# A change to a kernel

A Trainium2 kernel in raw Bass. Each change is traced through the code before it is run; then its result is given, and at the end why.

## The inputs

From the reference program:

~~~python
D_MODEL = 1024
BATCH = 1
SEQ = 512
DEPTH = 2
DEC_BATCH = 1
DEC_SEQ = 64
PAST_LEN = 256
CHUNK = 64
WINDOW = 128
WIN_CHUNKS = WINDOW // CHUNK
HEAD_DIM = 64
N_Q_HEADS = 8
N_KV_HEADS = 2
Q_PER_KV = N_Q_HEADS // N_KV_HEADS
ATT_WIDTH = N_Q_HEADS * HEAD_DIM
KV_WIDTH = N_KV_HEADS * HEAD_DIM
ROPE_THETA = 10000.0
GM_GROUPS = 4
GM_CH = 128
GM_WIDTH = GM_GROUPS * GM_CH
GM_CHUNK = 128
D_MIX = ATT_WIDTH + GM_WIDTH
D_IN = ATT_WIDTH + 2 * KV_WIDTH + 2 * GM_WIDTH
N_EXPERTS = 16
N_EXPERT_GROUPS = 4
EXPERTS_PER_GROUP = N_EXPERTS // N_EXPERT_GROUPS
TOP_K = 2
D_EXPERT = 512
ALPHA = (2 * DEPTH) ** 0.25
BETA = (8 * DEPTH) ** -0.25
LN_EPS = 1e-5
NEG_INF = -1e30
kernel_name = "hymba_swa_sink_gmlp_grouped_moe_stream_step"
_drawn_inputs = setup_inputs
def setup_inputs(seed: int = 0) -> dict:
    key = jax.random.key(seed)
    ks = jax.random.split(key, 24)
    f32 = jnp.float32
    n = lambda k, s: jax.random.normal(k, s, f32)
    cache_len = min(WINDOW, PAST_LEN)
    col_scale = jnp.concatenate([
        jnp.ones((ATT_WIDTH + KV_WIDTH,), f32), jnp.full((KV_WIDTH,), BETA, f32),
        jnp.full((GM_WIDTH,), BETA, f32), jnp.ones((GM_WIDTH,), f32)])
    return {
        "x_prompt": n(ks[0], (BATCH, SEQ, D_MODEL)),
        "x_sample": n(ks[1], (DEC_BATCH, DEC_SEQ, D_MODEL)),
        "cache_k": n(ks[2], (DEPTH, DEC_BATCH, cache_len, N_KV_HEADS, HEAD_DIM)),
        "cache_v": n(ks[3], (DEPTH, DEC_BATCH, cache_len, N_KV_HEADS, HEAD_DIM)),
        "w_in": n(ks[4], (DEPTH, D_MODEL, D_IN)) * (D_MODEL ** -0.5) * col_scale,
        "sinks": 0.5 * n(ks[5], (DEPTH, N_Q_HEADS)),
        "gm_ln_g": 1.0 + 0.02 * n(ks[6], (DEPTH, GM_GROUPS, GM_CH)),
        "gm_ln_b": 0.02 * n(ks[7], (DEPTH, GM_GROUPS, GM_CH)),
        "gm_ws": n(ks[8], (DEPTH, GM_GROUPS, GM_CHUNK, GM_CHUNK)) * (0.5 * GM_CHUNK ** -0.5),
        "gm_bs": 1.0 + 0.1 * n(ks[9], (DEPTH, GM_GROUPS, GM_CHUNK)),
        "out_norm_a": 1.0 + 0.02 * n(ks[10], (DEPTH, ATT_WIDTH)),
        "out_norm_b": 1.0 + 0.02 * n(ks[11], (DEPTH, GM_WIDTH)),
        "w_o": n(ks[12], (DEPTH, D_MIX, D_MODEL)) * (D_MIX ** -0.5) * BETA,
        "ln1_g": 1.0 + 0.02 * n(ks[13], (DEPTH, D_MODEL)),
        "ln1_b": 0.02 * n(ks[14], (DEPTH, D_MODEL)),
        "w_router": n(ks[15], (D_MODEL, N_EXPERTS)) * (D_MODEL ** -0.5),
        "router_bias": 0.01 * n(ks[16], (N_EXPERTS,)),
        "w_gate": n(ks[17], (DEPTH, N_EXPERTS, D_MODEL, D_EXPERT)) * (D_MODEL ** -0.5),
        "w_up": n(ks[18], (DEPTH, N_EXPERTS, D_MODEL, D_EXPERT)) * (D_MODEL ** -0.5) * BETA,
        "w_down": n(ks[19], (DEPTH, N_EXPERTS, D_EXPERT, D_MODEL)) * (D_EXPERT ** -0.5) * BETA,
        "ln2_g": 1.0 + 0.02 * n(ks[20], (DEPTH, D_MODEL)),
        "ln2_b": 0.02 * n(ks[21], (DEPTH, D_MODEL)),
    }
def setup_inputs(seed=0):
    import zlib
    import numpy as np
    out = dict(_drawn_inputs(seed))
    spreads = {}
    factors = {'sinks': 8.0, 'gm_ln_g': 7.362, 'gm_ln_b': 7.668, 'out_norm_a': 5.17, 'out_norm_b': 11.878}
    for name, (base, spread) in spreads.items():
        noise = np.random.default_rng([zlib.crc32(name.encode()), seed]).standard_normal(out[name].shape)
        drawn = base * np.exp(spread * noise) if base else spread * noise
        out[name] = __import__('jax').numpy.asarray(drawn.astype(out[name].dtype))
    for name, factor in factors.items():
        out[name] = (out[name] * factor).astype(out[name].dtype)
    return out
~~~

## The kernel

This version passes the check below. Parts that the changes do not touch are left out, as marked.

~~~python
from contextlib import ExitStack
import numpy as np
import concourse.bass as bass
from concourse import mybir
F32 = mybir.dt.float32
F32R = mybir.dt.float32r
I32 = mybir.dt.int32
BF16 = mybir.dt.bfloat16
U32 = mybir.dt.uint32
ALU = mybir.AluOpType
ACT = mybir.ActivationFunctionType
AX = mybir.AxisListType.X
P = 128
D = 1024
KT_N = D // P
SEQ, DEC, PAST = 512, 64, 256
DEPTH = 2
NT = 5
ROWS = NT * P
HALF = 512
NE = 16
# ... lines 22 to 38 left out
RB = 4
# ... lines 40 to 43 left out
def fill_plan():
    count = dict.fromkeys("ABCDEFGH", 0)
    at = {}
    def fill(name, bank):
        at[name] = (bank, count[bank], 0)
        count[bank] += 1
    for t in range(NT):
        for h in range(2):
            fill(("xt", t, h), "EF"[h])
# ... lines 53 to 89 stand in the diff
    for t in range(NT):
        for c in range(2):
            fill(("wo", c, t), "AB"[c])
        for h in range(2):
            fill(("rt", t, h), "CD"[h])
        fill(("logit", t), "H")
        fill(("turned logit", t), "H")
    fill("rank", "H")
    fill("index", "H")
    for name, bank in ((("xe", 0), "E"), (("xe", 1), "F"), ("gate", "A"), ("up", "B"), ("down0", "C"),
                       ("down1", "D"), ("ht", "G")):
        at[name] = (bank, count[bank], 2)
        count[bank] += NE
    return at, count
def build(nc, x_prompt, x_sample, cache_k, cache_v, w_in, sinks, gm_ln_g, gm_ln_b, gm_ws, gm_bs,
# ... lines 105 to 107 left out
    FILL, NFILL = fill_plan()
    ctx = ExitStack()
    with ctx:
# ... lines 111 to 114 left out
        def over(base, name, shape, dt=F32, at=0):
            return nc.alloc_sbuf_tensor_at(name, shape, dt, offset=base + at)
        x = sb("x", [P, NT, D])
        base_r = nc.sbuf_base
        raw = sb("raw", [P, RB, 4, HALF])
        w_hi = sb("w_hi", [P, RB, 4, HALF], F32R)
        w_lo = sb("w_lo", [P, RB, 4, HALF], F32R)
        base_t = nc.sbuf_base
        arena_t = sb("arena_t", [P, 2 * KT_N * ROWS])
        base_m = nc.sbuf_base
        arena_m = sb("arena_m", [P, NT * (3 * HALF + 256)])
        table = sb("table", [P, 4, HALF])
        rope = sb("rope", [P, NT, 2, 64])
        ident = sb("ident", [P, P])[:, :]
        small = sb("small", [P, 420])
        ints = sb("ints", [P, 2 * NT, 2], I32)
        wrt = sb("wrt", [P, KT_N, NE])
        ws = sb("ws", [P, 4, P])
        cache = sb("cache", [P, 2, P])
# ... lines 134 to 149 stand in the diff
        q = over(base_m, "q", [P, NT, HALF])
        u = over(base_m, "u", [P, NT, HALF], at=QB)
        gv = over(base_m, "gv", [P, NT, HALF], at=2 * QB)
# ... lines 153 to 159 stand in the diff
        rows = over(base_m, "rows", [P, 2, D])
        expert_out = over(base_m, "expert_out", [P, 2, D], at=QB)
        act_gate = over(base_m, "act_gate", [P, 2, HALF], at=2 * QB)
        hidden = over(base_m, "hidden", [P, 2, HALF], at=2 * QB + 8 * HALF)
        y_rows = over(base_m, "y_rows", [P, YB, 2, D])
        before, ones, iota = consts[:, 0:P], consts[:, P:2 * P], consts[:, 2 * P:3 * P]
        c0 = 3 * P
# ... lines 167 to 169 left out
        at = [0]
        def sm(*shape):
            n = int(np.prod(shape))
            at[0] += n
            v = small[:, at[0] - n:at[0]]
# ... lines 175 to 189 left out
        def rcols(k, n, name):
            return over(base_m, name, [P, n], at=3 * QB + 320 * k)
# ... lines 192 to 210 left out
        bank = {b: ctx.enter_context(nc.psum_tensor("bank" + b, [P, HALF], F32)) for b in "ABCDEFGH"}
        filled = {b: sem("filled" + b) for b in "ABCDEFGH"}
        freed = {b: sem("freed" + b) for b in "ABCDEFGH"}
        raw_in = [sem(f"raw_in{i}") for i in range(RB)]
        hi_done = sem("hi_done")
        lo_done = sem("lo_done")
# ... lines 217 to 219 left out
        held_pool, held_act, held_dve, held_pe, held_sp = (sem("held_" + n) for n in ("pool", "act", "dve", "pe", "sp"))
# ... lines 221 to 226 left out
        hi_k, hi_q, tril_done = sem("hi_k"), sem("hi_q"), sem("tril_done")
# ... lines 228 to 251 left out
        def nth(name, l, i=0, c=0):
            b, base, stride = FILL[name]
            return l * NFILL[b] + (i * stride if stride else 0) + (base + c + 1)
        def wait_filled(eng, name, l, i=0, c=0):
            eng.wait_ge(filled[FILL[name][0]], nth(name, l, i, c))
        def wait_free(eng, name, l, i=0, c=0):
            eng.wait_ge(freed[FILL[name][0]], nth(name, l, i, c))
        def wait_read(eng, name, l, i=0, c=0):
            eng.wait_ge(freed[FILL[name][0]], nth(name, l, i, c) + 1)
        def bank_of(name):
            return bank[FILL[name][0]]
        def done(ins, name):
            ins.then_inc(filled[FILL[name][0]], 1)
        def read(ins, name):
            ins.then_inc(freed[FILL[name][0]], 1)
        def y_count(l, t):
            return 16 * ((NT + YB - 1 - t % YB) // YB * l + (t // YB + 1))
        def unit_no(l, s, i=0):
            return l * UNITS + s + i * BODY_UNITS
# ... lines 271 to 274 left out
        def wait_slot(act, l, s):
# ... lines 276 to 280 left out
            else:
                wait_filled(act, ("proj", old // 2, NT - 1) if old < UNITS_PROJ else ("wo", (old - UNITS_PROJ) // 2, NT - 1), l)
        def split_hi(act, l, s, i=0, after=None, c=0):
            act.wait_ge(raw_in[s % RB], l * (UNITS // RB * 16) + i * (BODY_UNITS // RB * 16) + 16 * (s // RB + 1))
            if after == "half":
                wait_half(act, l, s - RB, i)
            elif after is not None:
                wait_filled(act, after, l, i, c)
            else:
                wait_slot(act, l, s)
            n = width(s)
            act.activation(w_hi[:, s % RB, :, 0:n], raw[:, s % RB, :, 0:n], ACT.Copy).then_inc(hi_done, 1)
        def split_lo(dve, l, s, i=0):
            dve.wait_ge(hi_done, unit_no(l, s, i) + 1)
            n = width(s)
            dve.tensor_tensor(w_lo[:, s % RB, :, 0:n], raw[:, s % RB, :, 0:n],
                              w_hi[:, s % RB, :, 0:n].bitcast(F32), ALU.subtract).then_inc(lo_done, 1)
        def wait_unit(pe, l, s, i=0):
            pe.wait_ge(lo_done, unit_no(l, s, i) + 1 + RB)
        def hi_out(act, name, l, dst, s, i=0, c=0):
            wait_filled(act, name, l, i, c)
            act.activation(dst, bank_of(name)[:, :].rearrange("p (k n) -> p k n", k=4), ACT.Copy).then_inc(s, 1)
# ... lines 303 to 309 left out
        def overflow(eng, l, past, body, apart, close=None):
            eng.wait_ge(slot_done, l + 1)
            eng.sem_inc(apart, 1)
# ... lines 313 to 326 left out
        def _(sp):
            def issue(s, dst, src):
                sp.dma_start(dst, src).then_inc(raw_in[s % RB], 16)
            def load(l, s, src, i=0, n=HALF):
                sp.wait_ge(lo_done, unit_no(l, s, i) + 1)
                if s < UNITS_PROJ:
                    sp.sem_inc(held_sp, 1)
                if s == RB:
                    sp.wait_ge(x_ready, NT * l + 1)
                    sp.sem_inc(held_sp, 1)
                issue(s, raw[:, s % RB, :, 0:n], src.rearrange("(t p) n -> p t n", p=P))
            def load_expert(l, s, src, i=0):
                sp.wait_ge(lo_done, unit_no(l, s, i) + 1)
                issue(s, raw[:, s % RB, :, :].rearrange("p (t h) n -> p t (h n)", t=src.shape[1]), src)
# ... lines 341 to 347 left out
                    load_expert(l, s + j, w_down[l, e, j * 256:(j + 1) * 256, :].rearrange("(r p) n -> p r n", r=2), i)
            for dst, src in ((ident[:, :], c_ident), (x[:, 0, :], x_prompt[0, 0:P, :])):
                sp.dma_start(dst, src).then_inc(x0_in, 16)
            past = new_past(sp)
            with sp.Fori(0, DEPTH) as l:
                s = 0
                for c0, n in ((HALF, 256), (0, HALF), (1280, HALF), (768, HALF)):
# ... lines 355 to 364 stand in the diff
                with sp.Fori(0, BODIES) as i:
                    for c in range(2):
                        gate_up(l, SO_BODY + EXPERT_UNITS * c, 2 * i + (1 + c), i)
                        down(l, SO_BODY + EXPERT_UNITS * c + 4, 2 * i + c, i)
                gate_up(l, SO_LAST, NE - 1)
                down(l, SO_LAST + 4, NE - 2)
                down(l, SO_LAST + 6, NE - 1)
                def block_units(e, b, ran):
                    srcs = [w[l, e, k * HALF:(k + 1) * HALF, :] for w in (w_gate, w_up) for k in range(2)]
                    srcs += [w_down[l, e, :, c * HALF:(c + 1) * HALF] for c in range(2)]
                    for n, src in enumerate(srcs):
                        sp.wait_ge(ov_dve, ran * DVE_STEPS + (1, 4, 5, 6, 7, 10)[n])
                        sp.dma_start(raw[:, n % RB, :, :], src.rearrange("(t p) n -> p t n", p=P)).then_inc(ov_unit, 16)
                def units_used(ran):
                    sp.wait_ge(ov_unit, ran * (16 * 6))
                    sp.sem_inc(held_sp, 1)
                    sp.wait_ge(ov_dve, ran * DVE_STEPS)
                    sp.sem_inc(held_sp, 1)
                overflow(sp, l, past, block_units, held_sp, units_used)
            for t in range(NT):
                sp.wait_ge(x_ready, NT * DEPTH + t + 1)
                if t < 4:
                    sp.dma_start(y_prompt[0, t * P:(t + 1) * P, :], x[:, t, :]).then_inc(stores, 16)
                else:
                    sp.dma_start(y_sample[0], x[0:DEC, 4, :]).then_inc(stores, 16)
            sp.wait_ge(stores, 16 * NT)
        @block.gpsimd
        def _(pool):
            def hold(s, v):
                pool.wait_ge(s, v)
                pool.sem_inc(held_pool, 1)
# ... lines 396 to 400 left out
            pool.sem_inc(x_ready, 1)
            hold(x1_in, 16)
            pool.sem_inc(x_ready, 1)
# ... lines 404 to 411 left out
            pool.sem_inc(x_ready, NT - 2)
            for s in range(2):
                pool.sem_inc(out_free[s], 1)
            past = new_past(pool)
            with pool.Fori(0, DEPTH) as l:
# ... lines 417 to 437 left out
                pool.dma_start(gmv_sample[l, 0], gv[0:DEC, 4, :]).then_inc(kv_out, 16)
# ... lines 439 to 480 left out
                for e in range(NE):
# ... lines 482 to 487 left out
                    pool.sem_inc(out_free[e % 2], 1)
# ... lines 489 to 522 left out
        def _(act):
# ... lines 524 to 528 left out
            for t in range(NT):
                rows_hi_x(0, t)
                if t == 0:
                    split_hi(act, 0, 0)
                    act.wait_ge(raw_in[1], 16)
                    act.sem_inc(held_act, 1)
# ... lines 535 to 539 left out
            with act.Fori(0, DEPTH) as l:
                def gelu(g, dst, t):
                    wait_filled(act, ("proj", g, t), l)
                    read(act.activation(dst[:, t, :], bank_of(("proj", g, t))[:, :], ACT.Gelu), ("proj", g, t))
                for s in (4, 5, 6, 7):
                    split_hi(act, l, s)
                def queries_out(t):
                    wait_filled(act, ("qt", t), l)
                    act.activation(q_hi[:, :, :], bank_of(("qt", t))[:, :].rearrange("p (a n) -> p a n", a=4), ACT.Copy).then_inc(hi_q, 1)
                def probs_out(t, js):
                    for j in js:
                        wait_filled(act, ("pt", t, j), l)
                        read(act.activation(probs_t[:, j % 2, :, :], bank_of(("pt", t, j))[:, :].rearrange("p (a n) -> p a n", a=4),
                                            ACT.Copy), ("pt", t, j))
                def exponentials(t):
                    act.wait_ge(top_done, NT * l + t + 1)
                    for h in range(8):
                        act.activation(probs[t][:, h // 2, h % 2, :], probs[t][:, h // 2, h % 2, :], ACT.Exp,
                                       bias=ntop[:, t % 2, h:h + 1], accum_out=den[:, t % 2, h:h + 1]).then_inc(exp_done, 1)
                    act.activation(esink[:, t % 2, :], sink_top[:, t % 2, :], ACT.Exp).then_inc(exp_done, 1)
                def sums_of_squares(t):
                    wait_read(act, ("gm", t), l)
                    act.sem_inc(held_act, 1)
                    wait_read(act, ("o", t), l)
                    act.activation(squares, q[:, t, :], ACT.Square, scale=HALF ** -0.5,
                                   accum_out=sq[:, t, 0:1])
                    act.drain()
                    act.activation(squares, u[:, t, :], ACT.Square, scale=HALF ** -0.5, accum_out=sq[:, t, 1:2])
                    act.drain()
                    act.activation(rms[:, t, :], sq[:, t, :], ACT.Sqrt, bias=eps).then_inc(rms_done, 1)
                def mixed_hi(t):
                    if t >= 2:
                        wait_filled(act, ("wo", 1, t - 2), l)
                        act.sem_inc(held_act, 1)
                    for h in range(2):
                        hi_out(act, ("mt", t, h), l, mt_hi[t % 2][:, 4 * h:4 * h + 4, :], hi_m)
                def gate_spread(a, b):
                    act.wait_ge(gm_var_done, NT * l + b)
                    act.activation(gm_sd[:, 4 * a:4 * b], gm_var[:, 4 * a:4 * b, 1], ACT.Sqrt, bias=eps).then_inc(gm_sd_done, 1)
                def row_spread(t):
                    act.wait_ge(var1_done, NT * l + t + 1)
                    act.activation(sd[:, t:t + 1], mv[:, t, 1:2], ACT.Sqrt, bias=eps).then_inc(sd1_done, 1)
                def router_rows_out(t):
                    for h in range(2):
                        wait_filled(act, ("rt", t, h), l)
# ... lines 585 to 627 stand in the diff
                sums_of_squares(4)
                row_spread(1)
                router_rows_out(0)
                mixed_hi(3)
                row_spread(2)
                router_rows_out(1)
                mixed_hi(4)
                row_spread(3)
                router_rows_out(2)
                split_hi(act, l, 12)
                router_rows_out(3)
                row_spread(4)
# ... lines 640 to 642 left out
                act.sem_inc(held_act, 1)
# ... lines 644 to 646 left out
                for s in (13, 14, 15):
                    split_hi(act, l, s)
                act.wait_ge(x1_out, 16 * NT * (l + 1))
                act.sem_inc(held_act, 1)
                for t in range(NT):
                    ins = act.activation(x[:, t, :], x[:, t, :], ACT.Copy, scale=ALPHA)
# ... lines 653 to 656 left out
                def gate(i, c):
                    wait_filled(act, "gate", l, i, c)
                    read(act.activation(act_gate[:, c % 2, :], bank_of("gate")[:, :], ACT.Silu), "gate")
                def hidden_hi(i, c):
                    hi_out(act, "ht", l, xt_hi[:, 2 + c % 2, 0:4, :], hi_h, i, c)
                def expert_rows_out(i, c):
                    act.wait_ge(out_free[c % 2], l * (NE // 2) + i + (c // 2 + 1))
                    act.sem_inc(held_act, 1)
# ... lines 665 to 696 left out
                def block_act(e, b, ran):
                    def hi(dst, src, after):
                        act.wait_ge(ov_pe, ran * PE_STEPS + after)
                        act.activation(dst, src, ACT.Copy).then_inc(ov_act, 1)
                    def unit_hi(n):
                        act.wait_ge(ov_unit, 16 * (ran * 6 + n + 1))
                        act.activation(w_hi[:, n % RB, :, :], raw[:, n % RB, :, :], ACT.Copy).then_inc(ov_act, 1)
# ... lines 704 to 713 left out
                    act.activation(expert_out[:, 0, 0:HALF], bank["C"][:, :], ACT.Copy).then_inc(ov_act, 1)
                    act.wait_ge(ov_sent, 16 * (ran + 1))
                overflow(act, l, past, block_act, held_act)
                with act.If(l < DEPTH - 1):
                    for s in range(RB):
                        if s % 2:
                            wait_filled(act, "down1", l, 0, NE - 2 + s // 2)
                        else:
                            wait_half(act, l, UNITS - RB + s)
# ... lines 723 to 725 left out
                act.sem_inc(held_act, 1)
                act.wait_ge(out_free[1], (NE // 2) * (l + 1) + 1)
                act.sem_inc(held_act, 1)
# ... lines 729 to 732 left out
                def weigh(t):
                    n = P if t < 4 else DEC
                    act.wait_ge(y_in[t % YB], y_count(l, t))
                    act.activation(y_rows[0:n, t % YB, 0, :], y_rows[0:n, t % YB, 0, :], ACT.Copy,
                                   scale=w12[0:n, t, 0:1]).then_inc(weighted, 1)
                def tail(more):
                    weigh(1)
                    for t in range(NT):
# ... lines 741 to 745 left out
                        act.activation(x[:, t, :], x[:, t, :], ACT.Identity, bias=shift_row[:, t:t + 1],
                                       scale=rs[:, t:t + 1]).then_inc(normalised, 1)
# ... lines 748 to 764 left out
        def _(dve):
            dve.sem_inc(lo_done, RB)
# ... lines 767 to 801 left out
            dve.sem_inc(held_dve, 1)
            with dve.Fori(0, DEPTH) as l:
                def keys_out(t):
# ... lines 805 to 807 left out
                    rotate(bank_of(name)[:, 0:P], 2, t, kv[:, t, 0:P], name).then_inc(k_done, 1)
                    dve.drain()
                def rotated_queries(t):
                    name = ("proj", 1, t)
                    wait_filled(dve, name, l)
                    rotate(bank_of(name)[:, :], 8, t, q[:, t, :], name).then_inc(q_done, 1)
                    dve.drain()
                def gate_stats(t):
                    wait_read(dve, ("proj", 2, t), l)
                    for g in range(4):
                        dve.bn_stats(gm_stats[:, 4 * t + g, :], gv[:, t, g * P:(g + 1) * P])
                    dve.drain()
                    for c in range(4 * t, 4 * t + 4):
                        ins = dve.bn_aggr(gm_var[:, c, :], gm_stats[:, c, :])
                    ins.then_inc(gm_var_done, 1)
                def gate_norm(t):
                    for g in range(4):
                        c = 4 * t + g
                        part = gv[:, t, g * P:(g + 1) * P]
                        dve.tensor_scalar(part, part, gm_var[:, c, 0:1], gm_rs[:, c:c + 1], ALU.subtract, ALU.mult)
                    dve.drain()
                    dve.tensor_tensor(gv[:, t, :], gv[:, t, :], table[:, 0, :], ALU.mult)
                    dve.drain()
                    dve.tensor_tensor(gv[:, t, :], gv[:, t, :], table[:, 1, :], ALU.add).then_inc(vn_done, 1)
                def gate_scale(a, b, n):
                    dve.wait_ge(gm_sd_done, 3 * l + n)
                    dve.reciprocal(gm_rs[:, 4 * a:4 * b], gm_sd[:, 4 * a:4 * b])
                    dve.drain()
                def attention_out(t):
                    dve.wait_ge(exp_done, 9 * NT * l + 9 * (t + 1))
                    dve.tensor_tensor(den[:, t % 2, :], den[:, t % 2, :], esink[:, t % 2, :], ALU.add)
                    dve.drain()
                    dve.reciprocal(rden[:, t % 2, :], den[:, t % 2, :])
                    dve.drain()
                    wait_filled(dve, ("o", t), l)
                    read(dve.tensor_tensor(q[:, t, :].rearrange("p (h d) -> p h d", h=8),
                                           bank_of(("o", t))[:, :].rearrange("p (h d) -> p h d", h=8),
                                           rden[:, t % 2, :].unsqueeze(2).to_broadcast([P, 8, 64]), ALU.mult), ("o", t))
                def scores_out(t):
# ... lines 847 to 862 left out
                def gmlp_out(t):
                    name = ("gm", t)
                    wait_read(dve, ("proj", 3, t), l)
                    wait_filled(dve, name, l)
                    for g in range(4):
                        part = u[:, t, g * P:(g + 1) * P]
                        ins = dve.scalar_tensor_tensor(out=part, in0=bank_of(name)[:, g * P:(g + 1) * P], scalar=bs[:, g:g + 1],
                                                       in1=part, op0=ALU.add, op1=ALU.mult)
                    read(ins, name)
                def rms_norm(t):
                    dve.wait_ge(rms_done, NT * l + t + 1)
                    dve.reciprocal(rn[:, t, :], rms[:, t, :])
                    dve.drain()
                    for b, v in enumerate((q, u)):
                        dve.scalar_tensor_tensor(out=v[:, t, :], in0=v[:, t, :], scalar=rn[:, t, b:b + 1],
                                                 in1=table[:, 2 + b, :], op0=ALU.mult, op1=ALU.mult).then_inc(norm_done, 1)
                def mixed_out(t):
                    for c in range(2):
                        name = ("wo", c, t)
                        wait_filled(dve, name, l)
                        part = x[:, t, c * HALF:(c + 1) * HALF]
                        read(dve.scalar_tensor_tensor(out=part, in0=part, scalar=ALPHA, in1=bank_of(name)[:, :],
# ... lines 885 to 901 left out
                def mixed_lo(t):
                    for h in range(2):
                        lo_out(dve, ("mt", t, h), l, mt_lo[t % 2][:, 4 * h:4 * h + 4, :], mt_hi[t % 2][:, 4 * h:4 * h + 4, :], hi_m,
                               2 * NT * l + (2 * t + h + 1))
                def expert_logits_out(t):
                    wait_filled(dve, ("logit", t), l)
                    read(dve.tensor_copy(logits_t[:, :], bank_of(("logit", t))[0:NE, 0:P]), ("logit", t))
                def logits_out(t):
                    name = ("turned logit", t)
# ... lines 911 to 917 stand in the diff
                    lo_out(dve, ("qt", t), l, q_lo[:, :, :], q_hi[:, :, :], hi_q, NT * l + t + 1)
                for t in range(NT):
                    keys_out(t)
                    if t == NT - 1:
                        split_lo(dve, l, 4)
                        split_lo(dve, l, 5)
                    rotated_queries(t)
                split_lo(dve, l, 6)
# ... lines 926 to 971 stand in the diff
                layer_norm(1)
                mixed_lo(3)
                expert_logits_out(0)
                rms_norm(4)
                mixed_out(2)
                logits_out(0)
                layer_norm(2)
                mixed_lo(4)
# ... lines 980 to 991 left out
                split_lo(dve, l, 12)
# ... lines 993 to 1119 left out
                def block_dve(e, b, ran):
# ... lines 1121 to 1133 left out
                    dve.tensor_tensor(hidden[:, 0, :], act_gate[:, 0, :], bank["B"][:, :], ALU.mult).then_inc(ov_dve, 1)
# ... lines 1135 to 1138 left out
                    dve.tensor_copy(expert_out[:, 0, HALF:D], bank["D"][:, :]).then_inc(ov_dve, 1)
                overflow(dve, l, past, block_dve, held_dve)
                def add_second(t):
# ... lines 1142 to 1144 left out
                    else:
                        dve.wait_ge(scaled, l + 1)
                        dve.sem_inc(held_dve, 1)
# ... lines 1148 to 1161 left out
                def gain(t):
                    dve.wait_ge(normalised, NT * l + t + 1)
                    xt = x[:, t, :].rearrange("p (a c) -> p a c", a=2)
                    ins = dve.tensor_tensor(xt, xt, table[:, 0:2, :], ALU.mult)
# ... lines 1166 to 1173 left out
                def tail(more):
                    dve.wait_ge(table2_in, 32 * l + 32)
                    dve.sem_inc(held_dve, 1)
# ... lines 1177 to 1194 left out
        def _(pe):
            for b in "ABCDEFGH":
                pe.sem_inc(freed[b], 1)
            pe.wait_ge(x0_in, 16 * 2)
            pe.sem_inc(held_pe, 1)
# ... lines 1200 to 1220 left out
            def projection(l, g, t, k):
                half_product(("proj", g, t), l, t, 2 * g + k, (xt_hi[:, t, :, :], xt_lo[:, t, :, :]), width(2 * g))
# ... lines 1223 to 1241 left out
            pe.sem_inc(held_pe, 1)
            with pe.Fori(0, DEPTH) as l:
                def turn_probs(t, js):
                    for j in js:
                        pe.wait_ge(exp_done, 9 * NT * l + (9 * t + 2 * j + 2))
                        turn(("pt", t, j), l, [probs[t][:, j, a, b * P:(b + 1) * P] for a in range(2) for b in range(2)])
                def values(t, j):
                    if j == 0:
                        wait_free(pe, ("o", t), l)
                    wait_read(pe, ("pt", t, j), l)
                    for a in range(2):
# ... lines 1253 to 1260 left out
                        for b in range(0 if t else 1, 2):
                            ins = pe.matmul(bank_of(("o", t))[:, h * 64:(h + 1) * 64], probs_t[:, j % 2, 2 * a + b, :], v[b],
# ... lines 1263 to 1265 left out
                def turn_queries(t):
                    turn(("qt", t), l, [q[:, t, j * P:(j + 1) * P] for j in range(4)])
                def scores(t, js):
                    if js[0] == 0:
                        wait_read(pe, ("qt", t), l)
                    k0 = t * P if t < NT - 1 else 5 * P
                    for j in js:
                        name = ("s", t, j)
                        side, jj = j % 2, j // 2
                        wait_free(pe, name, l)
                        for a in range(2):
                            for n, (qs, ks) in enumerate(((q_hi, keys_hi), (q_hi, keys_lo), (q_lo, keys_hi))):
                                ins = pe.matmul(bank_of(name)[:, a * 256:(a + 1) * 256],
# ... lines 1279 to 1284 stand in the diff
                    for g in range(4):
                        ins = pe.matmul(bank_of(("gm", t))[:, g * P:(g + 1) * P], ws_t[:, g, :], gv[:, t, g * P:(g + 1) * P],
                                        start=True, stop=True)
                    done(ins, ("gm", t))
                def turn_mixed(t):
                    for h, v in enumerate((q, u)):
                        pe.wait_ge(norm_done, 2 * NT * l + (2 * t + h + 1))
                        turn(("mt", t, h), l, [v[:, t, k * P:(k + 1) * P] for k in range(4)])
                def output(t, c):
                    if c == 0:
                        wait_read(pe, ("mt", t, 1), l)
                    for k in range(2):
                        half_product(("wo", c, t), l, t, UNITS_PROJ + 2 * c + k, (mt_hi[t % 2], mt_lo[t % 2]), HALF)
# ... lines 1298 to 1301 left out
                def expert_logits(t):
                    wait_read(pe, ("rt", t, 1), l)
                    wait_free(pe, ("logit", t), l)
                    for k in range(KT_N):
                        ins = pe.matmul(bank_of(("logit", t))[0:NE, 0:P], wrt[:, k, :], x1_t[:, k, :],
                                        start=(k == 0), stop=(k == KT_N - 1))
                    done(ins, ("logit", t))
                def turn_logits(t):
                    name = ("turned logit", t)
                    wait_read(pe, ("logit", t), l)
                    pe.sem_inc(held_pe, 1)
                    wait_free(pe, name, l)
                    pe.sem_inc(held_pe, 1)
                    done(pe.transpose(bank_of(name)[:, 0:NE], logits_t[:, :], ident[0:NE, 0:NE]), name)
# ... lines 1316 to 1371 stand in the diff
                        turn_mixed(t + 1)
                    if t >= 2:
                        expert_logits(t - 2)
                    output(t, 1)
                    turn_x1(t - 1)
                    if t >= 2:
                        turn_logits(t - 2)
# ... lines 1379 to 1385 left out
                pe.matmul(bank_of("rank")[:, 0:(NT + 1) * NE], before, pick[:, :], start=True, stop=False)
                for r in range(1, NT + 1):
                    ins = pe.matmul(bank_of("rank")[:, r * NE:(NT + 1) * NE], ones, pick[:, 0:(NT + 1 - r) * NE],
# ... lines 1389 to 1391 left out
                for e in range(2):
                    pe.wait_ge(in_slot_done, 2 * l + (e + 1))
                    for c in range(2 * NT):
                        ins = pe.matmul(bank_of("index")[:, 4 * e:4 * e + 4], in_slot[:, e, c, :], parts[:, c, :],
# ... lines 1396 to 1539 left out
~~~

## The check

Each version is built for the chip and then run in the instruction-level simulator with its race detector on. The run must end, and the outputs must be finite and agree with the reference within bounds. A version can fail by a data race, a semaphore race, a deadlock, NaN or inf, wrong values, a read of memory that it has not written, or a refusal by the build. The simulator fills memory that was never written with NaN and refuses most reads of bytes that still belong to an earlier tile. The race detector takes semaphore waits and drains, with what follows from them, as order. Queue order serves between TensorE's matmuls and transposes, except in the row-tile case below; on another engine it does not order a compute instruction's write after an earlier compute instruction's read, whatever the distance. It also counts as data races, when nothing orders them, two engines on one PSUM bank and 32-partition quadrant, reads included; two matmuls from different row tiles of one tiling mode into one bank and quadrant; and two Pool instructions in which different Q7 cores both read or both write the same 16 partitions, the cores being counted from each operand's start partition. A wait on an engine's compute instruction covers its earlier compute instructions. Most reads of SBUF or PSUM bytes last written under another tensor's name are refused, padding included.

## Change 1, to the kernel above

~~~diff
--- before.py
+++ after.py
@@ -53,37 +53,33 @@
     for t in range(NT):
         for g in range(2):
             fill(("proj", g, t), "ABCDGH"[(2 * t + g) % 6])
+    fill("kt0", "E")
+    fill("kt1", "F")
+    fill(("qt", 0), "H")
+    fill("wst", "G")
     for t in range(NT):
         fill(("proj", 2, t), "A")
+        for j in range(4):
+            fill(("s", t, j), "CD"[j % 2])
+        fill(("proj", 3, t), "B")
         if t:
             for j in range(4):
-                fill(("s", t - 1, j), "CD"[j % 2])
-        fill(("proj", 3, t), "B")
-        if t >= 2:
-            for j in range(4):
-                fill(("pt", t - 2, j), "EF"[j % 2])
-            fill(("o", t - 2), "G")
-        if t == 0:
-            fill("kt0", "E")
-            fill("kt1", "F")
-        if t == 1:
-            fill("wst", "G")
-        if t == NT - 1:
-            fill(("gm", 0), "H")
-        fill(("qt", t), "H")
-    fill(("gm", 1), "D")
-    fill(("gm", 2), "H")
-    fill(("gm", 3), "B")
-    for j in range(4):
-        fill(("s", NT - 1, j), "CD"[j % 2])
-    for t in (NT - 2, NT - 1):
-        for j in range(4):
-            fill(("pt", t, j), "EF"[j % 2])
-        fill(("o", t), "G")
-        if t == NT - 2:
+                fill(("pt", t - 1, j), "EF"[j % 2])
+            fill(("o", t - 1), "G")
+        if t + 1 < NT:
+            fill(("qt", t + 1), "H")
+        if t == 3:
+            fill(("gm", 0), "C")
+            fill(("gm", 1), "D")
+        if t == 4:
             for h in range(2):
                 fill(("mt", 0, h), "EF"[h])
-    fill(("gm", 4), "H")
+    fill(("gm", 2), "C")
+    fill(("gm", 3), "D")
+    for j in range(4):
+        fill(("pt", NT - 1, j), "EF"[j % 2])
+    fill(("o", NT - 1), "G")
+    fill(("gm", 4), "C")
     for t in range(1, NT):
         for h in range(2):
             fill(("mt", t, h), "EF"[h])
@@ -134,16 +130,16 @@
         XT = 8 * D
         xt = over(base_t, "xt", [P, NT, 2, KT_N, P], F32R)
         xt_hi, xt_lo = xt[:, :, 0, :, :], xt[:, :, 1, :, :]
-        keys_hi = over(base_t, "keys_hi", [P, 7 * P], F32R)
-        keys_lo = over(base_t, "keys_lo", [P, 7 * P], F32R, at=3584)
         probs_t = over(base_t, "probs_t", [P, 2, 4, P], at=XT)
         ws_t = over(base_t, "ws_t", [P, 4, P], at=XT + 4096)
         consts = over(base_t, "consts", [P, 3 * P + 46 + 8 * NT], at=XT + 6144)
-        x1_t = over(base_t, "x1_t", [P, KT_N, P])
-        logits_t = over(base_t, "logits_t", [NE, P], at=4096)
+        x1_t = over(base_t, "x1_t", [P, KT_N, P], at=2 * XT)
+        logits_t = over(base_t, "logits_t", [NE, P], at=2 * XT + 4096)
         RAW = 16 * HALF
         probs = [over(base, f"probs{t}", [P, 4, 2, 256], at=at) for t, (base, at) in enumerate(
-            ((base_r, 0), (base_r, RAW), (base_t, 2 * XT), (base_t, 3 * XT), (base_t, 4 * XT)))]
+            ((base_r, 0), (base_r, RAW), (base_t, 0), (base_t, 2 * XT), (base_t, 3 * XT)))]
+        keys_hi = over(base_r, "keys_hi", [P, 7 * P], F32R, at=3 * RAW)
+        keys_lo = over(base_r, "keys_lo", [P, 7 * P], F32R, at=3 * RAW + 3584)
         q_hi = over(base_r, "q_hi", [P, 4, P], F32R, at=2 * RAW)
         q_lo = over(base_r, "q_lo", [P, 4, P], F32R, at=2 * RAW + 2048)
         QB = 4 * NT * HALF
@@ -153,7 +149,7 @@
         kv = over(base_m, "kv", [P, NT, 256], at=3 * QB)
         rope_a = over(base_m, "rope_a", [P, HALF], at=QB + 3 * 4 * HALF)
         rope_b = over(base_m, "rope_b", [P, HALF], at=QB + 4 * 4 * HALF)
-        mt = [over(base, f"mt{n}", [P, 2, KT_N, P], F32R, at=at) for n, (base, at) in enumerate(((base_m, 2 * QB), (base_t, 2 * XT)))]
+        mt = [over(base, f"mt{n}", [P, 2, KT_N, P], F32R, at=at) for n, (base, at) in enumerate(((base_t, 0), (base_m, 2 * QB)))]
         mt_hi, mt_lo = ([m[:, n, :, :] for m in mt] for n in range(2))
         squares = ws[:, :, :].rearrange("p g n -> p (g n)")
         ln1_shift = over(base_m, "ln1_shift", [P, 2, NT * HALF])[:, :, 0:HALF]
@@ -355,10 +351,9 @@
                     for k in range(2):
                         load(l, s, w_in[l, k * HALF:(k + 1) * HALF, c0:c0 + n], n=n)
                         s += 1
-                for s, free in ((8, ("pt", 0, 3)), (9, ("pt", 1, 3)), (11, None), (10, ("s", NT - 1, 3))):
-                    if free is not None:
-                        wait_filled(sp, free, l)
-                        sp.sem_inc(held_sp, 1)
+                for s, free in ((8, ("pt", 0, 3)), (9, ("pt", 1, 3)), (10, ("s", NT - 1, 3)), (11, ("s", NT - 1, 3))):
+                    wait_filled(sp, free, l)
+                    sp.sem_inc(held_sp, 1)
                     c, k = (s - UNITS_PROJ) // 2, s % 2
                     load(l, s, w_o[l, k * HALF:(k + 1) * HALF, c * HALF:(c + 1) * HALF])
                 gate_up(l, SO_MOE, 0)
@@ -585,43 +580,52 @@
                         read(act.activation(x1_t[:, 4 * h:4 * h + 4, :],
                                             bank_of(("rt", t, h))[:, :].rearrange("p (a n) -> p a n", a=4), ACT.Copy), ("rt", t, h))
                 gelu(2, gv, 0)
-                gelu(3, u, 0)
+                act.wait_ge(lo_done, unit_no(l, 7) + 1 + RB)
+                act.sem_inc(held_act, 1)
                 wait_filled(act, "kt0", l)
                 act.activation(keys_hi[:, P:5 * P], bank_of("kt0")[:, :], ACT.Copy).then_inc(hi_k, 1)
-                for part in (keys_hi, keys_lo):
-                    act.activation(part[:, 0:P], ident, ACT.Copy, scale=0.0)
                 wait_filled(act, "kt1", l)
                 act.activation(keys_hi[:, 5 * P:7 * P], bank_of("kt1")[:, 0:2 * P], ACT.Copy).then_inc(hi_k, 1)
                 queries_out(0)
-                for t in range(1, NT):
+                for part in (keys_hi, keys_lo):
+                    act.activation(part[:, 0:P], ident, ACT.Copy, scale=0.0)
+                act.drain()
+                act.sem_inc(hi_k, 1)
+                gelu(3, u, 0)
+                queries_out(1)
+                exponentials(0)
+                gelu(2, gv, 1)
+                wait_filled(act, ("proj", 3, 1), l)
+                act.sem_inc(held_act, 1)
+                wait_filled(act, "wst", l)
+                read(act.activation(ws_t[:, :, :], bank_of("wst")[:, :].rearrange("p (g n) -> p g n", g=4), ACT.Copy), "wst")
+                gelu(3, u, 1)
+                probs_out(0, range(4))
+                queries_out(2)
+                exponentials(1)
+                for t in (2, 3):
                     gelu(2, gv, t)
-                    if t >= 2:
-                        probs_out(t - 2, range(2))
-                        if t == NT - 1:
-                            split_hi(act, l, 8)
-                        probs_out(t - 2, range(2, 4))
+                    probs_out(t - 1, range(4))
                     gelu(3, u, t)
-                    if t == 1:
-                        wait_filled(act, "wst", l)
-                        read(act.activation(ws_t[:, :, :], bank_of("wst")[:, :].rearrange("p (g n) -> p g n", g=4), ACT.Copy), "wst")
-                    queries_out(t)
-                    exponentials(t - 1)
-                    if t == 2:
-                        gate_spread(0, 2)
-                    if t == 3:
-                        gate_spread(2, 4)
-                split_hi(act, l, 9)
-                gate_spread(4, NT)
+                    queries_out(t + 1)
+                    exponentials(t)
+                    gate_spread(2 * t - 4, 2 * t - 2)
                 sums_of_squares(0)
                 sums_of_squares(1)
+                probs_out(3, range(2))
+                split_hi(act, l, 8)
+                gelu(2, gv, 4)
+                probs_out(3, range(2, 4))
+                mixed_hi(0)
+                split_hi(act, l, 9)
+                gelu(3, u, 4)
                 split_hi(act, l, 10)
-                probs_out(3, range(4))
-                mixed_hi(0)
+                exponentials(4)
                 split_hi(act, l, 11)
-                exponentials(4)
                 probs_out(4, range(4))
+                mixed_hi(1)
+                gate_spread(4, NT)
                 sums_of_squares(2)
-                mixed_hi(1)
                 sums_of_squares(3)
                 row_spread(0)
                 mixed_hi(2)
@@ -911,7 +915,7 @@
                     wait_filled(dve, name, l)
                     read(dve.tensor_copy(logits[:, t * NE:(t + 1) * NE], bank_of(name)[:, 0:NE]), name)
                 def keys_lo_out(name, n, a, b):
-                    dve.wait_ge(hi_k, 2 * l + n)
+                    dve.wait_ge(hi_k, 3 * l + n)
                     read(dve.tensor_tensor(keys_lo[:, a:b], bank_of(name)[:, 0:b - a], keys_hi[:, a:b].bitcast(F32),
                                            ALU.subtract), name)
                 def queries_lo_out(t):
@@ -926,46 +930,48 @@
                 split_lo(dve, l, 7)
                 dve.wait_ge(layer_in, 96 * l + 96)
                 dve.sem_inc(held_dve, 1)
-                gate_stats(0)
                 keys_lo_out("kt0", 1, P, 5 * P)
                 keys_lo_out("kt1", 2, 5 * P, 7 * P)
                 queries_lo_out(0)
-                for t in range(1, NT):
-                    if t >= 3:
-                        attention_out(t - 3)
-                    scores_out(t - 1)
+                gate_stats(0)
+                scores_out(0)
+                queries_lo_out(1)
+                for t in range(1, 4):
+                    scores_out(t)
+                    if t >= 2:
+                        attention_out(t - 2)
                     gate_stats(t)
                     if t == 3:
                         gate_scale(0, 2, 1)
                         gate_norm(0)
                         gate_norm(1)
-                    if t == 4:
-                        split_lo(dve, l, 8)
-                        gate_scale(2, 4, 2)
-                        gmlp_out(0)
-                        gate_norm(2)
-                        gate_norm(3)
-                        split_lo(dve, l, 9)
-                    queries_lo_out(t)
+                    queries_lo_out(t + 1)
+                gmlp_out(0)
                 gmlp_out(1)
+                scores_out(4)
                 attention_out(2)
-                scores_out(4)
+                rms_norm(0)
+                split_lo(dve, l, 8)
+                rms_norm(1)
+                gate_scale(2, 4, 2)
+                gate_norm(2)
+                gate_norm(3)
+                mixed_lo(0)
+                split_lo(dve, l, 9)
+                gate_stats(4)
+                attention_out(3)
+                split_lo(dve, l, 10)
                 gmlp_out(2)
                 gmlp_out(3)
-                rms_norm(0)
-                split_lo(dve, l, 10)
-                mixed_lo(0)
+                split_lo(dve, l, 11)
+                mixed_lo(1)
                 gate_scale(4, NT, 3)
                 gate_norm(4)
-                split_lo(dve, l, 11)
-                attention_out(3)
-                rms_norm(1)
+                attention_out(4)
+                rms_norm(2)
                 gmlp_out(4)
-                mixed_lo(1)
                 mixed_out(0)
                 layer_norm(0)
-                attention_out(4)
-                rms_norm(2)
                 mixed_lo(2)
                 rms_norm(3)
                 mixed_out(1)
@@ -1279,6 +1285,16 @@
                                                 qs[64 * side:64 * side + 64, 2 * jj + a, :],
                                                 ks[64 * side:64 * side + 64, k0:k0 + 256], start=(n == 0), stop=(n == 2))
                         done(ins, name)
+                def attention_end(t):
+                    if t == 0:
+                        wait_read(pe, "wst", l)
+                        pe.sem_inc(held_pe, 1)
+                    turn_probs(t, (0, 1))
+                    values(t, 0)
+                    values(t, 1)
+                    turn_probs(t, (2, 3))
+                    values(t, 2)
+                    values(t, 3)
                 def gmlp(t):
                     pe.wait_ge(vn_done, NT * l + t + 1)
                     wait_free(pe, ("gm", t), l)
@@ -1316,56 +1332,54 @@
                 for t in range(NT):
                     projection(l, 2, t, 0)
                     if t:
-                        scores(t - 1, (0, 1))
+                        scores(t, (0, 1))
                     projection(l, 2, t, 1)
-                    if t:
-                        scores(t - 1, (2, 3))
-                    if t >= 2:
-                        turn_probs(t - 2, (0, 1))
-                    if t == NT - 1:
-                        wait_read(pe, "wst", l)
-                        pe.sem_inc(held_pe, 1)
-                        gmlp(0)
-                    projection(l, 3, t, 0)
-                    if t >= 2:
-                        values(t - 2, 0)
-                        values(t - 2, 1)
-                        turn_probs(t - 2, (2, 3))
-                    projection(l, 3, t, 1)
-                    if t >= 2:
-                        values(t - 2, 2)
-                        values(t - 2, 3)
                     if t == 0:
                         pe.wait_ge(k_done, NT * (l + 1))
                         turn("kt0", l, [kv[:, n, 0:P] for n in range(4)])
                         pe.wait_ge(ws_in, 48 * l + 48)
                         turn("kt1", l, [cache[:, 0, :], kv[:, 4, 0:P]])
                         pe.wait_ge(q_done, NT * (l + 1))
-                    if t == 1:
+                        turn_queries(0)
                         pe.wait_ge(tril_done, l + 1)
                         turn("wst", l, [ws[:, g, :] for g in range(4)])
+                        projection(l, 3, 0, 0)
                         wait_read(pe, "kt1", l)
                         pe.sem_inc(held_pe, 1)
-                    turn_queries(t)
-                gmlp(1)
-                scores(NT - 1, (0, 1))
+                        pe.wait_ge(hi_k, 3 * l + 3)
+                        pe.sem_inc(held_pe, 1)
+                        scores(0, (0, 1))
+                        projection(l, 3, 0, 1)
+                        scores(0, (2, 3))
+                    else:
+                        scores(t, (2, 3))
+                        if t == 1:
+                            projection(l, 3, 1, 0)
+                            projection(l, 3, 1, 1)
+                            attention_end(0)
+                        else:
+                            turn_probs(t - 1, (0, 1))
+                            projection(l, 3, t, 0)
+                            values(t - 1, 0)
+                            values(t - 1, 1)
+                            turn_probs(t - 1, (2, 3))
+                            if t == NT - 1:
+                                turn_mixed(0)
+                            projection(l, 3, t, 1)
+                            values(t - 1, 2)
+                            values(t - 1, 3)
+                    if t + 1 < NT:
+                        turn_queries(t + 1)
+                    if t == 3:
+                        gmlp(0)
+                        gmlp(1)
+                output(0, 0)
                 gmlp(2)
-                scores(NT - 1, (2, 3))
                 gmlp(3)
-                def attention_end(t):
-                    turn_probs(t, (0, 1))
-                    values(t, 0)
-                    values(t, 1)
-                    turn_probs(t, (2, 3))
-                    values(t, 2)
-                    values(t, 3)
-                attention_end(NT - 2)
-                turn_mixed(0)
-                output(0, 0)
                 attention_end(NT - 1)
-                gmlp(4)
                 turn_mixed(1)
                 output(0, 1)
+                gmlp(4)
                 for t in range(1, NT):
                     output(t, 0)
                     if t + 1 < NT:
~~~

### Trace

1. Hunks in order.
   - `fill_plan`: new fill order. `kt0`, `kt1`, `("qt", 0)` and `wst` come first; `s` stays on C/D, `pt` on E/F, `o` on G; `gm` moves to C/D; `mt` 0 comes before `pt` 4.
   - Overlays: keys move to raw slot 3, `probs` 2/3/4 to xt tiles 0/2/3, `x1_t` and `logits_t` to tile 2, `mt[0]` to tile 0, `mt[1]` to gv tiles 0-3.
   - SP: units 8, 9, 10, 11 in order, with 10 and 11 behind `("s", NT - 1, 3)`.
   - Act: reordered; new waits on `lo_done` and `("proj", 3, 1)`; a third `hi_k` increment.
   - DVE: `hi_k` count 3l+n; reordered.
   - PE: `scores(t)` moves into trip t, `attention_end` moves up, new `hi_k` wait.

2. Does the PE order match the plan, bank by bank?
   - C: the plan gives s(0..3), gm0, s(4), gm2, gm4, then `rt`. PE runs `gmlp(0)` at the end of trip 3 before `scores(4, ...)`, then `gmlp(2)` after `output(0, 0)`, and `gmlp(4)` before the tail loop.
   - D: the same with gm1 and gm3.
   - E/F: kt, pt0, pt1, pt2, pt3, mt0, pt4, mt1. PE issues `turn_mixed(0)` after `turn_probs(3, (2, 3))` and before `attention_end(4)`.
   - G: wst, o0..o4. H: qt0..qt4, then the logits.
   - DVE frees C in the order scores_out(3), gmlp_out(0), scores_out(4), gmlp_out(2), gmlp_out(4). Each name has one filler and one reader, so the counts agree.

3. Overlay bytes. A raw slot is 4·512·4 = 8192 bytes. keys_hi and keys_lo take 3584 each, 7168 in slot 3; q_hi and q_lo take 4096 in slot 2. A probs tensor takes 4·2·256·4 = 8192, exactly one xt tile. mt takes 2·8·128·4 = 8192, which is xt tile 0 or gv tiles 0-3 at 2048 each. x1_t takes 4096 and logits_t starts behind it.

4. Can keys overwrite raw unit 7 while it is being read? Act first runs `act.wait_ge(lo_done, unit_no(l, 7) + 1 + RB)`, and each `split_lo` waited on `hi_done`. Both readers of slots 2 and 3 are finished, which covers q_hi too. At the other end SP waits for `("s", NT - 1, 3)` before loads 10 and 11, so the last matmuls on q_hi and keys are complete.

5. Are the zero columns of the keys present for `scores(0, ...)`? Act writes `part[:, 0:P]`, then `act.drain()`, then `act.sem_inc(hi_k, 1)`. Increments per layer are kt0, kt1, zeros, so DVE waits 3l+1 and 3l+2 and PE waits 3l+3. All three come from Act. The Trainium skill's PSUM page warns that a sequencer increment is no completion signal for work only dispatched, and says a drain waits for the engine to go idle. Here the drain stands before the increment, and the check counts drains as order. This is the thinnest link. The non-zero columns close through `wait_read(pe, "kt1", l)`.

6. xt tiles against projections.
   - probs2 (tile 0) is written after scores(2), which follow projection(3,0).
   - probs3 (tile 2) follows scores(3) in trip 3, while projection(3,2) ended in trip 2.
   - probs4 (tile 3) follows scores(4), after projection(3,3).
   - Tile 1: probs_t is written after `("pt", 0, j)`, issued after `projection(l, 3, 1, 1)`. ws_t is written after `wait_filled(act, ("proj", 3, 1), l)`.

   The fill wait covers earlier TensorE instructions, so tile reuse is ordered.

7. Second overlay users. mixed_hi(0) writes tile 0 after mt(0,0) fills, behind turn_probs(2). mixed_hi(1) writes gv 0-3 after `turn_mixed(1)`, issued behind gmlp(0..3). The printed Pool DMA reads gv tile 4, outside mt[1]. x1_t lands on probs3 after `turn_x1(0)`, behind turn_probs(3). `mixed_hi(2)` and later wait for wo(1, t-2). The hidden Pool lines are not printed.

8. Parity buffers. `scores_out(2)` now precedes `attention_out(0)`; formerly the latter came first and guarded them. Can exponentials(2) overwrite den[:,0] before attention_out(0) reads it?
   - Act runs probs_out(1, range(4)) first, and pt(1,2) follows values(1,0) on PE.
   - values(1,0) has `wait_free(pe, ("o", t), l)`, which needs o0 freed, the last instruction of attention_out(0).
   - Likewise exponentials(3) sits behind o1, and exponentials(4) behind probs_out(3, 2..3), hence o2.

   Covered.

9. The reverse direction: can scores_out(2) overwrite ntop or sink_top slot 0 under exponentials(0)? The pt wait alone counts eight exponentials, not the ninth on sink_top. But s(2,0) is issued after values(0, ...), which `wait_read(pe, ("pt", t, j), l)`; that increment is Act's probs_out(0), later than exponentials(0) on Act's queue. The same holds for t = 3 and t = 4. For hidden scratch in scores_out: s(t+1) waits on qt(t+1) being read by DVE, an instruction after scores_out(t), so successive calls are ordered.

10. Deadlock, trips 0 to 3.
    - Trip 0: kt, qt0 and wst need only earlier DVE work. Act takes kt0, kt1, qt0 and the zeros, then gelu(3,u,0). PE scores(0,(2,3)) needs C freed by scores_out(0).
    - wst holds G until Act passes proj(3,1). PE reaches that projection before attention_end(0), whose `wait_read(pe, "wst", l)` is then met.
    - Trip 2: values(1,0) needs attention_out(0), behind scores_out(2), whose fills PE already issued.
    - Trip 3: gmlp(0) needs gate_norm(0), which needs gate_spread(0,2), last in Act's t = 2 body. gate_spread(2,4) needs gate_stats(3). No loop.

11. Deadlock from trip 4.
    - s(4,0) needs gmlp_out(0), s(4,1) needs gmlp_out(1); both precede scores_out(4) on DVE and need only gm0 and gm1.
    - Act's sums of squares 0 and 1 need gm0, gm1, o0, o1, all freed. probs_out(3,0..1) lets values(3,0..1) go.
    - rms_norm(0) feeds turn_mixed(0); E/F are freed by probs_out(3,2..3) before mixed_hi(0).
    - mixed_lo(0) then lets output(0,0) go, with units 8 and 9 split. split_hi(10) stands behind gelu(3,u,4) on Act, which needs proj(3,4), whose last half is issued right after turn_mixed(0).
    - gm2 and gm3 fill before attention_end(4). gmlp_out(2) frees C before gmlp(4).
    - split_lo(11) follows exponentials(4), which follows scores_out(4).
    - gate_spread(4) needs gate_stats(4), done earlier. output(0,1) and gmlp(4) precede mixed_out(0).

    No cycle is found.

12. PSUM operands. s keeps side 0 on C and side 1 on D, so no two row tiles of one tiling mode share a bank. In the reordered code, banks go back to PE only through freed counts. Act and DVE meet on one bank only through hi-then-lo pairs chained by `hi_k`, `hi_q` and `hi_m`. q_hi is rewritten only after qt(t+1) fills, behind scores(t).

13. Weighing. Bank order, unit order, overlays and parity buffers all close on printed lines. The riskiest new access is PE's read of the moved keys, zero columns included, closed by `wait_read(pe, "kt1", l)` and by `pe.wait_ge(hi_k, 3 * l + 3)` behind Act's drain. Residual risk lies in the left-out Pool and scores_out lines; a data race would be the likely failure. The forecast is a pass.

Verdict before the run: it passes the check (chance of passing: 80 in 100).

### Result

The version passed the check.

## Why change 1 passed

A near version read memory that it had not written, or went out of bounds:

~~~text
RuntimeError: Attempt to read data for sbuf tensor raw (id: 7) accessed memory that's potentially conflicting with
  - keys_hi_60 (line 112, 
~~~

From that version to this one:

~~~diff
--- before.py
+++ after.py
@@ -134,9 +134,9 @@
         ws_t = over(base_t, "ws_t", [P, 4, P], at=XT + 4096)
         consts = over(base_t, "consts", [P, 3 * P + 46 + 8 * NT], at=XT + 6144)
-        x1_t = over(base_t, "x1_t", [P, KT_N, P])
-        logits_t = over(base_t, "logits_t", [NE, P], at=4096)
+        x1_t = over(base_t, "x1_t", [P, KT_N, P], at=2 * XT)
+        logits_t = over(base_t, "logits_t", [NE, P], at=2 * XT + 4096)
         RAW = 16 * HALF
         probs = [over(base, f"probs{t}", [P, 4, 2, 256], at=at) for t, (base, at) in enumerate(
-            ((base_r, 0), (base_r, RAW), (base_t, 2 * XT), (base_t, 3 * XT), (base_t, 4 * XT)))]
+            ((base_r, 0), (base_r, RAW), (base_t, 0), (base_t, 2 * XT), (base_t, 3 * XT)))]
         keys_hi = over(base_r, "keys_hi", [P, 7 * P], F32R, at=3 * RAW)
         keys_lo = over(base_r, "keys_lo", [P, 7 * P], F32R, at=3 * RAW + 3584)
@@ -150,5 +150,5 @@
         rope_a = over(base_m, "rope_a", [P, HALF], at=QB + 3 * 4 * HALF)
         rope_b = over(base_m, "rope_b", [P, HALF], at=QB + 4 * 4 * HALF)
-        mt = [over(base, f"mt{n}", [P, 2, KT_N, P], F32R, at=at) for n, (base, at) in enumerate(((base_t, 2 * XT), (base_m, 2 * QB)))]
+        mt = [over(base, f"mt{n}", [P, 2, KT_N, P], F32R, at=at) for n, (base, at) in enumerate(((base_t, 0), (base_m, 2 * QB)))]
         mt_hi, mt_lo = ([m[:, n, :, :] for m in mt] for n in range(2))
         squares = ws[:, :, :].rearrange("p g n -> p (g n)")
@@ -581,4 +581,6 @@
                                             bank_of(("rt", t, h))[:, :].rearrange("p (a n) -> p a n", a=4), ACT.Copy), ("rt", t, h))
                 gelu(2, gv, 0)
+                act.wait_ge(lo_done, unit_no(l, 7) + 1 + RB)
+                act.sem_inc(held_act, 1)
                 wait_filled(act, "kt0", l)
                 act.activation(keys_hi[:, P:5 * P], bank_of("kt0")[:, :], ACT.Copy).then_inc(hi_k, 1)
@@ -625,6 +627,4 @@
                 gate_spread(4, NT)
                 sums_of_squares(2)
-                sums_of_squares(3)
-                row_spread(0)
                 sums_of_squares(3)
                 row_spread(0)
~~~

The easiest place to break is the new home of the keys: `keys_hi` and `keys_lo` now lie in raw slot 3 (`at=3 * RAW`), the slot that unit 7 was loaded into.

Act writes `keys_hi` once `kt0` has filled. That fill waits for `k_done` and stands behind `projection(l, 2, 0, ...)`, which uses units 4 and 5. DVE runs `split_lo(dve, l, 7)` after all `keys_out` and `rotated_queries` calls, so nothing in `kt0` shows that unit 7 has been read.

The passing version adds `act.wait_ge(lo_done, unit_no(l, 7) + 1 + RB)` before that write. With l = 0 the value is 7 + 1 + 4 = 12: the 4 initial increments and eight splits, units 0 to 7. It covers slot 2 too, where `q_hi` overlays unit 6.

The near version lacks the wait. Its message refuses a read of `raw` that conflicts with `keys_hi_60`, so the keys landed first. The reader is likely `split_lo` of unit 7; the message does not name it. The other differing lines move `probs`, `x1_t`, `logits_t` and `mt`, or drop two repeated calls, and touch neither tensor.

The deciding rule is from the check and message: most reads of bytes last written under another tensor's name are refused.

The trace in hindsight. The forecast was right. Step 4 decided it: it asked about unit 7 and closed it with the `lo_done` wait. Step 13 ranked PE's read of the moved keys, zero columns included, as riskiest instead; the near run failed at a read of `raw` in slot 3.

Step 2, "one filler and one reader": `kt0` is read by Act and by DVE; only DVE's read increments `freed`.

Step 10, "need only earlier DVE work": PE also waits for `ws_in` at 48 * l + 48 before `kt1` and for `tril_done` before `wst`.

Step 11, "need only gm0 and gm1": `gmlp_out` also has `wait_read(dve, ("proj", 3, t), l)`.

Step 12, "only through hi-then-lo pairs chained by `hi_k`, `hi_q` and `hi_m`": the list is short, since Act's `hi_out` of `ht` is a hi copy too and increments `hi_h`.

The pass settles the doubts of steps 5 and 13 for the simulator, including left-out Pool and `scores_out` lines; the chip was not run.

To carry over. When a tensor is overlaid on a staging slot, check that the first writer waits for the last reader of that slot's old contents, here DVE's `split_lo` of unit 7, and not merely for its own input.
